# Reordered tail of the second layer norm: which feature blocks go first, and which PSUM tiles hold them ahead of time

A Trainium2 kernel in Tile, reviewed for correctness before it was run.

## The reference

~~~python
import jax, jax.numpy as jnp
from jax import lax
import numpy as np
D_MODEL = 2048
BATCH = 1
SEQ = 256
DEPTH = 1
DEC_BATCH = 8
DEC_SEQ = 4
PAST_LEN = 2048
PAGE_SIZE = 128
HEAD_DIM = 128
HEADS_PER_GROUP = 4
GROUPS = ((128, 1), (512, 4), (2048, 16))
N_GROUPS = 3
N_ATT_HEADS = N_GROUPS * HEADS_PER_GROUP
ATT_WIDTH = N_ATT_HEADS * HEAD_DIM
ATT_OUT = HEADS_PER_GROUP * HEAD_DIM
BAND = 128
ATT_SCALE = HEAD_DIM ** -0.5
Q_BLOCK = 128
D_CONV = D_MODEL
CONV_W = 3
D_FF = 5632
LN_EPS = 1e-5
ALPHA = (2.0 * DEPTH) ** 0.25
BETA = (8.0 * DEPTH) ** -0.25
kernel_name = 'hybrid_shortconv_dilated_swa_convffn_step'
def _proj_sizes():
    return (D_CONV, D_CONV, D_CONV, ATT_WIDTH, ATT_WIDTH, ATT_WIDTH, D_MODEL, D_MODEL)
def _split_points():
    pts, acc = [], 0
    for s in _proj_sizes()[:-1]:
        acc += s
        pts.append(acc)
    return pts
def _layernorm(x, g, b):
    xf = x.astype(jnp.float32)
    mu = jnp.mean(xf, axis=-1, keepdims=True)
    var = jnp.mean(jnp.square(xf - mu), axis=-1, keepdims=True)
    return ((xf - mu) * lax.rsqrt(var + LN_EPS) * g.astype(jnp.float32) + b.astype(jnp.float32)).astype(x.dtype)
def _causal_dwconv(u, prev, w):
    t = u.shape[1]
    up = jnp.concatenate([prev.astype(u.dtype), u], axis=1)
    y = sum(w[i] * up[:, i:i + t] for i in range(CONV_W))
    return y.astype(u.dtype), up[:, t:]
def _alibi_slopes():
    h = jnp.arange(1, N_ATT_HEADS + 1, dtype=jnp.float32)
    return jnp.exp2(-8.0 * h / N_ATT_HEADS).reshape(N_GROUPS, HEADS_PER_GROUP)
def _dilated_band_prompt(q, k, v, slopes, dil):
    n, s, h, dh = q.shape
    u = s // dil
    nblk = -(-u // Q_BLOCK)
    upad = nblk * Q_BLOCK
    def classes(a, front):
        a = a.reshape(n, u, dil, h, dh).transpose(0, 2, 1, 3, 4)
        return jnp.pad(a, ((0, 0), (0, 0), (front, upad - u), (0, 0), (0, 0)))
    qb = classes(q, 0).reshape(n, dil, nblk, Q_BLOCK, h, dh)
    def windows(a):
        a = classes(a, Q_BLOCK).reshape(n, dil, nblk + 1, Q_BLOCK, h, dh)
        return jnp.concatenate([a[:, :, :-1], a[:, :, 1:]], axis=3)
    kw, vw = windows(k), windows(v)
    qi = jnp.arange(Q_BLOCK)[:, None]
    kj = jnp.arange(2 * Q_BLOCK)[None, :]
    du = Q_BLOCK + qi - kj
    uk = jnp.arange(nblk)[:, None, None] * Q_BLOCK + kj[None] - Q_BLOCK
    valid = (du >= 0) & (du <= BAND) & (uk >= 0)
    bias = slopes[:, None, None] * (dil * du).astype(jnp.float32)[None]
    sc = jnp.einsum('nrbqhd,nrbkhd->nrbhqk', qb, kw).astype(jnp.float32) * ATT_SCALE - bias
    sc = jnp.where(valid[None, None, :, None], sc, -jnp.inf)
    m = jnp.max(sc, axis=-1, keepdims=True)
    p = jnp.exp(sc - m)
    den = jnp.sum(p, axis=-1, keepdims=True)
    o = jnp.einsum('nrbhqk,nrbkhd->nrbqhd', p / den, vw.astype(jnp.float32))
    lse = jnp.swapaxes((m + jnp.log(den))[..., 0], 3, 4)
    def back(a):
        a = a.reshape((n, dil, upad) + a.shape[4:])[:, :, :u]
        a = jnp.swapaxes(a, 1, 2)
        return a.reshape((n, s) + a.shape[3:])
    return back(o), back(lse)
def _dilated_band_sample(q, k_all, v_all, slopes, dil):
    t = q.shape[1]
    l = k_all.shape[1] - t
    j = jnp.arange(BAND + 1)
    idx = l + jnp.arange(t)[:, None] - dil * j[None, :]
    valid = idx >= 0
    idx = jnp.maximum(idx, 0)
    kg = k_all[:, idx]
    vg = v_all[:, idx]
    sc = jnp.einsum('nthd,ntjhd->nhtj', q, kg).astype(jnp.float32) * ATT_SCALE \
        - slopes[:, None, None] * (dil * j).astype(jnp.float32)
    sc = jnp.where(valid, sc, -jnp.inf)
    m = jnp.max(sc, axis=-1, keepdims=True)
    p = jnp.exp(sc - m)
    den = jnp.sum(p, axis=-1, keepdims=True)
    o = jnp.einsum('nhtj,ntjhd->nthd', p / den, vg.astype(jnp.float32))
    lse = jnp.swapaxes((m + jnp.log(den))[..., 0], 1, 2)
    return o, lse
def _layer(x, conv_mix_prev, kv_prev, conv_ffn_prev, w_in, w_conv_mix, w_branch_a, w_branch_b, w_out,
           ln1_g, ln1_b, w_up, w_conv_ffn, w_down, ln2_g, ln2_b):
    n, t, _ = x.shape
    z = jnp.einsum('ntd,de->nte', x, w_in)
    h, gate_b, gate_c, q, k, v, g_a, g_b = jnp.split(z, _split_points(), axis=-1)
    ya, conv_mix_new = _causal_dwconv(gate_c * h, conv_mix_prev, w_conv_mix)
    ya = gate_b * ya
    shp = (n, t, N_GROUPS, HEADS_PER_GROUP, HEAD_DIM)
    q, k, v = q.reshape(shp), k.reshape(shp), v.reshape(shp)
    slopes = _alibi_slopes()
    outs, lses, kv_new = [], [], []
    for g, (win, dil) in enumerate(GROUPS):
        kg, vg = k[:, :, g], v[:, :, g]
        if kv_prev is None:
            o, l = _dilated_band_prompt(q[:, :, g], kg, vg, slopes[g], dil)
        else:
            kg = jnp.concatenate([kv_prev[g][:, :, 0].astype(x.dtype), kg], axis=1)
            vg = jnp.concatenate([kv_prev[g][:, :, 1].astype(x.dtype), vg], axis=1)
            o, l = _dilated_band_sample(q[:, :, g], kg, vg, slopes[g], dil)
        keep = min(win, kg.shape[1])
        kv_new.append(jnp.stack([kg[:, kg.shape[1] - keep:], vg[:, vg.shape[1] - keep:]], axis=2))
        outs.append(o)
        lses.append(l)
    wg = jax.nn.softmax(jnp.stack(lses), axis=0)
    yb = jnp.einsum('gnth,gnthd->nthd', wg, jnp.stack(outs)).reshape(n, t, ATT_OUT).astype(x.dtype)
    mixed = jax.nn.sigmoid(g_a) * (ya @ w_branch_a) + jax.nn.sigmoid(g_b) * (yb @ w_branch_b)
    x1 = _layernorm(ALPHA * x + mixed @ w_out, ln1_g, ln1_b)
    a, b = jnp.split(x1 @ w_up, 2, axis=-1)
    a, conv_ffn_new = _causal_dwconv(a, conv_ffn_prev, w_conv_ffn)
    y = _layernorm(ALPHA * x1 + (jax.nn.silu(a) * b) @ w_down, ln2_g, ln2_b)
    return y, conv_mix_new, kv_new, conv_ffn_new
def setup_inputs(seed: int = 0) -> dict:
    key = jax.random.key(seed)
    ks = jax.random.split(key, 24)
    f32 = jnp.float32
    def nrm(k, shape, scale):
        return jax.random.normal(k, shape, f32) * scale
    col_scale = jnp.concatenate([jnp.full((sz,), sc, f32) for sz, sc in
                                 zip(_proj_sizes(), (BETA, 1.0, 1.0, 1.0, 1.0, BETA, 1.0, 1.0))])
    w_in = nrm(ks[0], (D_MODEL, sum(_proj_sizes())), D_MODEL ** -0.5) * col_scale
    kv_shape = lambda win: (DEC_BATCH, min(win, PAST_LEN), 2, HEADS_PER_GROUP, HEAD_DIM)
    return {
        'x_prompt': nrm(ks[1], (BATCH, SEQ, D_MODEL), 1.0),
        'x_sample': nrm(ks[2], (DEC_BATCH, DEC_SEQ, D_MODEL), 1.0),
        'state_conv_mix': nrm(ks[3], (DEC_BATCH, CONV_W - 1, D_CONV), 1.0),
        'cache_kv0': nrm(ks[4], kv_shape(GROUPS[0][0]), 1.0),
        'cache_kv1': nrm(ks[5], kv_shape(GROUPS[1][0]), 1.0),
        'cache_kv2': nrm(ks[6], kv_shape(GROUPS[2][0]), 1.0),
        'state_conv_ffn': nrm(ks[7], (DEC_BATCH, CONV_W - 1, D_FF), 1.0),
        'w_in': w_in,
        'w_conv_mix': nrm(ks[8], (CONV_W, D_CONV), CONV_W ** -0.5),
        'w_branch_a': nrm(ks[9], (D_CONV, D_MODEL), BETA * D_CONV ** -0.5),
        'w_branch_b': nrm(ks[10], (ATT_OUT, D_MODEL), BETA * ATT_OUT ** -0.5),
        'w_out': nrm(ks[11], (D_MODEL, D_MODEL), BETA * D_MODEL ** -0.5),
        'ln1_g': 1.0 + nrm(ks[12], (D_MODEL,), 0.02),
        'ln1_b': nrm(ks[13], (D_MODEL,), 0.02),
        'w_up': nrm(ks[14], (D_MODEL, 2 * D_FF), BETA * D_MODEL ** -0.5),
        'w_conv_ffn': nrm(ks[15], (CONV_W, D_FF), CONV_W ** -0.5),
        'w_down': nrm(ks[16], (D_FF, D_MODEL), BETA * D_FF ** -0.5),
        'ln2_g': 1.0 + nrm(ks[17], (D_MODEL,), 0.02),
        'ln2_b': nrm(ks[18], (D_MODEL,), 0.02),
    }
def reference(x_prompt, x_sample, state_conv_mix, cache_kv0, cache_kv1, cache_kv2, state_conv_ffn,
              w_in, w_conv_mix, w_branch_a, w_branch_b, w_out, ln1_g, ln1_b,
              w_up, w_conv_ffn, w_down, ln2_g, ln2_b):
    weights = (w_in, w_conv_mix, w_branch_a, w_branch_b, w_out, ln1_g, ln1_b,
               w_up, w_conv_ffn, w_down, ln2_g, ln2_b)
    nb = x_prompt.shape[0]
    zeros_mix = jnp.zeros((nb, CONV_W - 1, D_CONV), x_prompt.dtype)
    zeros_ffn = jnp.zeros((nb, CONV_W - 1, D_FF), x_prompt.dtype)
    y_prompt, cm_p, kv_p, cf_p = _layer(x_prompt, zeros_mix, None, zeros_ffn, *weights)
    y_sample, cm_s, kv_s, cf_s = _layer(x_sample, state_conv_mix, (cache_kv0, cache_kv1, cache_kv2),
                                        state_conv_ffn, *weights)
    return (y_prompt, y_sample, cm_p, kv_p[0], kv_p[1], kv_p[2], cf_p,
            cm_s, kv_s[0], kv_s[1], kv_s[2], cf_s)
_drawn_inputs = setup_inputs
def setup_inputs(seed=0):
    import zlib
    import numpy as np
    out = dict(_drawn_inputs(seed))
    spreads = {}
    factors = {'ln1_g': 7.991, 'ln1_b': 7.592, 'ln2_g': 8.015, 'ln2_b': 8.047}
    for name, (base, spread) in spreads.items():
        noise = np.random.default_rng([zlib.crc32(name.encode()), seed]).standard_normal(out[name].shape)
        drawn = base * np.exp(spread * noise) if base else spread * noise
        out[name] = __import__('jax').numpy.asarray(drawn.astype(out[name].dtype))
    for name, factor in factors.items():
        out[name] = (out[name] * factor).astype(out[name].dtype)
    return out
~~~

## The kernel before

This version passed the check below.

Parts that the change does not touch are left out, as marked.

~~~python
import math
from contextlib import ExitStack
import numpy as np
import concourse.bass as bass
import concourse.tile as tile
from concourse import mybir
from concourse._compat import with_exitstack
F32 = mybir.dt.float32
F32R = mybir.dt.float32r
AF = mybir.ActivationFunctionType
ALU = mybir.AluOpType
AX = mybir.AxisListType
PSUM = bass.MemoryType.PSUM
P = 128
D = 2048
KD = D // P
SEQ = 256
NB, NT = 8, 4
NS = NB * NT
T = SEQ + NS
H = T // 2
HG = H + 1
HX = 2 * HG + 2
FF = 5632
KF = FF // P
HK = KD // 2
THIRDS = (16, 16, 12)
NG, NH = 3, 4
DIL = (1, 4, 16)
BAND = 128
SCALE = P**-0.5
EPS = 1e-5
ALPHA = 2.0**0.25
UW = SEQ + 2 + NB * (NT + 2)
YW = UW - 2
BIG = 1e30
SW = NG * P + NG * NS
NC = 4
NI = SEQ // NC
NW = P // NC
NQ = P // 32
MB = 1 + 2 + 2
SLOPE = [[float(np.float32(2.0 ** (-8.0 * (g * NH + j + 1) / (NG * NH)))) for j in range(NH)] for g in range(NG)]
C_ID = 0
C_SB = C_ID + P
C_BM = C_SB + SW
C_TM = C_BM + NB * NS
C_M0 = C_TM + NT
C_M1 = C_M0 + NG * P
C_W = C_M1 + NG * 2 * P
R_WCM = 0
R_WCF = R_WCM + KD * 3
R_LN = R_WCF + KF * 3
R_SM = R_LN + 4 * KD
R_SF = R_SM + KD * 2 * NB
R_W = R_SF + KF * 2 * NB
NB_QKV = 3 * NG * NH
N_CT = 18
N_REST = 48
N_PIECE = 2
N_WARM = 17
PACE = 12, 13
LATER = 3
N_MOVES = 7
SUM_R = 0, 1, 2, 3
SUM_ALL = 4, 5, 6, 7, 12, 13, 14, 15
PLAIN = range(8, 12)
OUT_ORDER = (0, 2), (2, 2), (4, 2), (8, 2), (6, 2), (10, 2), (12, 2), (14, 2)
N_FILL = 3, 14
MEAN_HI, MEAN_LO, DEV_HI, DEV_LO = range(0, P, 32)
@with_exitstack
def layer_kernel(ctx: ExitStack, tc: tile.TileContext, ins, outs):
    nc = tc.nc
    pe, dve, act, pool, sp = nc.tensor, nc.vector, nc.scalar, nc.gpsimd, nc.sync
    big = ctx.enter_context(tc.tile_pool(name="big", bufs=1))
    wp = ctx.enter_context(tc.tile_pool(name="wp", bufs=3))
    wk = ctx.enter_context(tc.tile_pool(name="wk", bufs=2))
    ps = ctx.enter_context(tc.tile_pool(name="ps", bufs=5, space=PSUM))
    uid = [0]
    def nm(s):
        uid[0] += 1
        return f"{s}_{uid[0]}"
    def sb(pl, shape, tag, dt=F32, bufs=None):
        return pl.tile(shape, dt, tag=tag, name=nm(tag), bufs=bufs)
    def acc(half=H):
        return sb(ps, [P, half, 2], "acc")
    def h2(ap):
        return ap.rearrange("p (h a) -> p h a", h=2)
    def h3(ap):
        return ap.rearrange("p k (h a) -> p k h a", h=2)
    def t2(ap):
        return ap.rearrange("p (a h) -> p h a", h=2)
    def att(cols=512):
        return sb(ps, [P, cols], "att", bufs=2)
    def f32(ap):
        return ap.bitcast(F32)
    loads = [0]
    w_load = [None]
    steps_on = [False]
    no_sync = mybir.DependencyInfo(mybir.DependencyClass.NoSync, mybir.DependencyReason.DATA)
    def behind(i, after):
        tc.add_manual_dep(i.ins, after.ins.name, no_sync, reason="pace")
    copies = [(outs["o_rest"][n], ins["rest"][n]) for n in range(N_REST)]
    copies += [(outs["o_" + c][n], ins[c][n]) for n in range(N_CT) for c in ("ck", "cv")]
    def copy_rest(after):
        if copies:
            behind(sp.dma_start(*copies.pop()), after)
    w_split = []
    def half_block(st, k0, n):
        hi = sb(wp, [P, HK, P], "whi", F32R, bufs=4)
        lo = sb(wp, [P, HK, P], "wlo", F32R, bufs=4)
        w_split[:] = split(hi[:, :n, :], lo[:, :n, :], st[:, k0 : k0 + n, :])
        return hi, lo, n
    def weight_list():
        for b in range(3, NB_QKV + 3 * KD):
            yield ins["w_in"][b], KD
        for gate, w, nk in ((0, "w_a", KD), (KD, "w_b", NH)):
            for i in range(KD):
                yield ins["w_in"][NB_QKV + 3 * KD + gate + i], KD
                yield ins[w][i], nk
        for i in range(KD):
            yield ins["w_out"][i], KD
        f = wd = 0
        for nf in THIRDS:
            for _ in range(2 * nf):
                yield ins["w_up"][f], KD
                f += 1
            for _ in range(KD):
                yield ins["w_down"][wd : wd + nf * P * P].rearrange("(p c) -> p c", p=P), nf
                wd += nf * P * P
    w_left = weight_list()
    def prepare():
        src, nk = next(w_left, (None, 0))
        if nk == 0:
            return
        st = sb(wp, [P, KD, P], "wst")
        src = src.rearrange("p (k c) -> p k c", c=P)
        loads[0] += 1
        for k0 in range(0, nk, HK if loads[0] == 1 else nk):
            k = slice(k0, k0 + (HK if loads[0] == 1 else nk))
            d = sp.dma_start(st[:, k, :], src[:, k])
        n = loads[0]
        w_load[0] = d
        if n >= 20 and n % 10 in (0, 3, 7):
            copy_rest(d)
        w_ready.append([half_block(st, k0, min(HK, nk - k0)) for k0 in range(0, nk, HK)])
    last_mm = [None]
    prompt = [None, 0]
    soon, some_time = [], []
    def some_moves(n):
        for _ in range(n):
            for todo in (soon, some_time):
                if todo:
                    todo.pop(0)()
                    break
    def prompt_step():
        some_moves(N_MOVES)
        if prompt[0]:
            prompt[1] -= 1
            if prompt[1] <= 0:
                prompt[1] = next(prompt[0], None)
                if prompt[1] is None:
                    prompt[0] = None
    def product(x):
        w = w_ready.pop(0)
        if not w_ready:
            prepare()
        if steps_on[0]:
            next(steps, None)
        o = acc(x[0].shape[-1])
        mms(o, w, x)
        prompt_step()
        return o.rearrange("p a h -> p h a")
    def mms(out, w, x):
        nk = sum(n for _, _, n in w)
        k = 0
        for hi, lo, n in w:
            for c in range(n):
                xh_k, xl_k = (t[:, k].rearrange("p h a -> p a h") for t in x)
                pe.matmul(out, hi[:, c, :], xh_k, start=k == 0, stop=False)
                pe.matmul(out, hi[:, c, :], xl_k, start=False, stop=False)
                last_mm[0] = pe.matmul(out, lo[:, c, :], xh_k, start=False, stop=k == nk - 1)
                k += 1
    def split(hi, lo, src):
# ... lines 185 to 190 left out
    dve.memset(f32(zero), 0.0)
    o = sb(ps, [P, T], "acc")
    for _ in range(N_WARM):
        pe.matmul(o, zero[:, :P], zero, start=True, stop=True)
    xh = sb(big, [P, KD, HX], "xh", F32R)[:, :, : 2 * HG].rearrange("p k (h a) -> p k h a", h=2)
    xl = sb(big, [P, KD, HX], "xl", F32R)[:, :, : 2 * HG].rearrange("p k (h a) -> p k h a", h=2)
# ... lines 197 to 206 left out
    for k0 in range(0, KD, N_PIECE):
        k = slice(k0, k0 + N_PIECE)
        if k0 == N_PIECE:
            i_table = act.copy(sb(wk, [P, 2], "wgb", bufs=2), f32(zero[:, :2]))
        i_x = (act if k0 <= N_PIECE else sp).dma_start(xs[:, k], x_in[:, k])
        if k0 == N_PIECE:
            behind(i_x, i_table)
# ... lines 214 to 216 left out
    for k0 in range(0, KD, N_PIECE):
        k = slice(k0, k0 + N_PIECE)
        h = slice(k0 % HK, k0 % HK + N_PIECE)
        parts = (
            (xh[:, k, :, :H], xl[:, k, :, :H], xs[:, k].rearrange("p k (a h) -> p k h a", h=2)),
            (w_two_hi[:, :, k], w_two_lo[k0 // HK][:, :, h], w_two[:, :, k]),
            (w_one_hi[k0 // HK][:, h], w_one_lo[k0 // HK][:, h], w_one[:, k]),
        )
        for n, (hi, lo, src) in enumerate(parts):
            if k0 or n == 2:
                casts.append(act.copy(hi, src))
            else:
                for c in range(N_PIECE):
                    e = (slice(None),) * (1 + n) + (slice(c, c + 1),)
                    if n == 0:
                        casts.append(act.copy(hi[e], src[e]))
                    else:
                        rests.append(dve.tensor_copy(hi[e], src[e]))
        rests += [dve.tensor_tensor(lo, src, f32(hi), ALU.subtract) for hi, lo, src in parts]
    for row in (casts, rests):
        for before, i in zip(row, row[1:]):
# ... lines 238 to 240 left out
    def first_three():
        prepare()
        o = [acc() for _ in range(3)]
        def first_w(lo, b, k):
            if b < 2:
                return w_two_lo[k // HK][:, b, k % HK] if lo else w_two_hi[:, b, k]
            return (w_one_lo if lo else w_one_hi)[k // HK][:, k % HK]
        before = None
        for k0 in range(0, KD, N_PIECE):
            for term in range(3):
                for blocks in ((0, 1), (2,)):
                    for k in range(k0, k0 + N_PIECE):
                        xk = x[term == 1][:, k].rearrange("p h a -> p a h")
                        for b in blocks:
                            i = pe.matmul(
                                o[b], first_w(term == 2, b, k), xk,
                                start=k == 0 and term == 0, stop=k == KD - 1 and term == 2,
                            )
                            if before is not None:
                                behind(i, before)
                            before = i
# ... lines 262 to 316 left out
    def to_features(j):
        squares(o_squares, o_two)
        for c in range(NC):
            to = oT.rearrange("p (a h i c) -> p a c h i", a=2, h=2, c=NC // 2)[:, c % 2, c // 2]
            for d in range(0, P, 32):
                move(some_time, (c * 32, d), to[d : d + 32], o_squares[c * 32 : (c + 1) * 32, :, d : d + 32], True)
        some_time.append(lambda: split(h2(ybh[:, j])[:, :, :P], h2(ybl[:, j])[:, :, :P], h2(oT)))
    o_next = []
    def output_row():
        j, v, sums = o_next.pop()
        po = sb(ps, [P, SEQ], "acc")
        row = []
        for h in range(2):
            for b in range(2 + h):
                for c in range(NC):
                    at = slice(c * NW, (c + 1) * NW)
                    row.append(pe.matmul(
                        po[at, h * P : (h + 1) * P], sT[:, 2 * h + b, at], v[:, b if b <= h else 2 + c],
                        start=b == 0, stop=b == 1 + h,
                    ))
# ... lines 337 to 340 left out
    def squares(out, src):
        behind(dve.transpose(out, src), w_split[1])
    def move(todo, quadrants, out, src, on_dve=False):
        if len(set(quadrants)) == 1:
            pool.tensor_copy(out, src)
        elif on_dve:
            todo.append(lambda: behind(dve.tensor_copy(out, src), w_split[1]))
        else:
            todo.append(lambda: behind(act.copy(out, src), w_split[0]))
    def moved(out, src):
# ... lines 351 to 353 left out
    def prompt_attention(j, q, kT, vT):
        k_class = kT[:, :, :SEQ].rearrange("p g (i c) -> p g c i", c=NC)
        s3 = [att((2 + h) * P) for h in range(2)]
        row = [last_mm[0]]
        for h in range(2):
            near = (1 + h) * P
            for g in range(NG):
                for c in range(NC):
                    at = slice(c * NW, (c + 1) * NW)
                    keys, k = (slice(near + (g - 1) * NI, near + g * NI), k_class[:, g, c]) if g else (
                        slice(0, near), kT[:, 0, :near])
                    row.append(pe.matmul(
                        s3[h][at, keys], q[:, g, h * P + c * NW : h * P + (c + 1) * NW], k, start=True, stop=True
                    ))
        if o_next:
# ... lines 369 to 373 left out
        for h in range(2):
            near = (1 + h) * P
            for g in range(NG):
                at = slice(near + (g - 1) * NI, near + g * NI) if g else slice(0, near)
                dve.scalar_tensor_tensor(
                    s[h][:, at], m_far[:, h, g - 1] if g else m_near[h], -SLOPE[g][j] / SCALE, s3[h][:, at],
                    ALU.mult, ALU.add,
                )
# ... lines 382 to 413 left out
    def far_tile(tile, w, sums, b):
        n = NH // 2
        rows = slice(b * NT, (b + 1) * NT)
        for h in range(2):
            j = slice(h * n, (h + 1) * n)
            t = tile[:, h * n_half : (h + 1) * n_half]
            yield t, t, w[:, j, rows], sums[:, j, :, rows].rearrange("p j q t -> p j t q")
    def near_tile(tile, w, sums, t, b0):
        n = NB // 4
# ... lines 423 to 439 left out
    def folded(part):
        t, _, _, out = part
        behind(dve.tensor_reduce(
            out, t.rearrange("p (a b q c) -> p a b q c", a=out.shape[1], b=out.shape[2], c=32), AX.X, ALU.add,
            apply_transpose=True,
        ), w_split[1])
    def sample_steps():
# ... lines 447 to 461 left out
        def four_parts(out, sums, **flags):
            return [
                pe.matmul(by_row(out[q * 32 : (q + 1) * 32]), sel, sums[:, :, q], **flags) for q in range(NQ)
            ]
        ps_s = []
        def key_sums():
            pk = att(NG * P)
            row = []
            for g in range(NG):
                row += four_parts(pk[:, g * P : (g + 1) * P], sums_k[g], start=True, stop=True)
            ps_s.append(att(NG * NS))
            row += [
                pe.matmul(
                    ps_s[0][j * NS : (j + 1) * NS, k * NS : (k + 1) * NS], q_s[:, k, j, :],
                    k_s[:, k, j, :], start=True, stop=True,
                )
                for k in range(NG) for j in range(NH)
# ... lines 479 to 504 left out
        def new_output():
            p = att(P)
            in_a_row([last_mm[0]] + [
                pe.matmul(p[j * NS : (j + 1) * NS], sTn[:, j * NS : (j + 1) * NS], vn[:, j, :], start=True, stop=True)
                for j in range(NH)
            ])
            act.copy(o_sb, p)
        def output():
            po = att(P)
            row = [last_mm[0]]
            for g in range(NG):
# ... lines 516 to 518 left out
            split(*(h3(t)[:, :, :, P:] for t in (ybh, ybl)), oT.rearrange("p (j a h) -> p j h a", j=NH, h=2))
        for i, o in enumerate(range(0, P, 32)):
            if i == 1:
                dve.tensor_tensor(sel, ident[:, :32], ident[:, 32:64], ALU.add)
# ... lines 523 to 528 left out
        def load(which, n):
            tiles[which, n] = t = sb(wk, [P, 2048], "cache", bufs=3)
            behind(sp.dma_start(t, ins[which][n]), w_load[0])
        parts = {}
        def multiply(u, h, which, n, t):
            w, sums = (q_s, sums_k) if which == "ck" else (sT.rearrange("p g (j r) -> p g j r", j=NH), sums_v)
            if h:
                pass
            elif n < 2:
                parts[u] = list(near_tile(tiles[which, n], w[:, 0], sums[0], t, n * NB // 2))
            else:
                g, b = 1 + (n - 2) // NB, (n - 2) % NB
                parts[u] = list(far_tile(tiles[which, n], w[:, g], sums[g], b))
            weighted(parts[u][h], h == 1)
        def fold(u, h):
            folded(parts[u][h])
        near = [(n, t) for n in range(2) for t in range(NT)]
        far = [(n, 0) for n in range(2, N_CT)]
        u = 0
        now = LATER
        for which, order in (("ck", far + near), ("cv", near + far)):
            for i, (n, t) in enumerate(order):
                for h in range(2):
                    when = now + (2 * i + h) * PACE[0] // PACE[1]
# ... lines 553 to 576 left out
    for j in range(NH):
        for g in range(NG):
            q = (q_first.pop(0) if q_first else product(x)).rearrange("p h a -> p (a h)")
            act.copy(
                q_all[:, j, g].rearrange("p (h c i) -> p h c i", h=2, c=NC),
# ... lines 582 to 586 left out
            elif j == 1:
                for dst, src in ((prm, ins["prm"]),) if g else ((cst, ins["cst"][:, :C_BM]),):
                    behind(sp.dma_start(dst, src), w_load[0])
            steps_on[0] = j * NG + g >= NH * NG - 1 - LATER
# ... lines 591 to 622 left out
    def gated(out, y, o, add=None):
        yt = y[:, SEQ : SEQ + NB * (NT + 2)].rearrange("p (b r) -> p b r", b=NB)
        for a, b, c in zip(of_halves(h2(out)), of_tokens(y[:, :SEQ], yt[:, :, 2:]), of_halves(o)):
            if add is None:
                dve.tensor_tensor(a, b, c, ALU.mult)
            elif len(a.shape) == 3:
                dve.scalar_tensor_tensor(a, c, add, b, ALU.add, ALU.mult)
            else:
                for h in range(2):
                    dve.scalar_tensor_tensor(a[:, h], c[:, h], add, b[:, h], ALU.add, ALU.mult)
# ... lines 633 to 653 left out
        pg = product(x)
        sg = sb(wk, [P, T], "h", bufs=2)
        act.activation(h2(sg), pg, AF.Sigmoid)
        o = product((h3(yah), h3(yal)))
        dve.tensor_tensor(h2(ma[:, i]), h2(sg), o, ALU.mult)
    for _ in steps:
        pass
    steps_on[0] = False
    mxh = sb(big, [P, KD, T], "yah", F32R)
    mxl = sb(big, [P, KD, T], "yal", F32R)
    for i in range(KD):
        pg = product(x)
        sg = sb(wk, [P, T], "h", bufs=2)
        act.activation(h2(sg), pg, AF.Sigmoid)
        o = product((h3(ybh), h3(ybl)))
        m = sb(wk, [P, T], "ya", bufs=2)
        dve.tensor_tensor(h2(m), h2(sg), o, ALU.mult)
        pool.tensor_tensor(m, m, ma[:, i], ALU.add)
        split(mxh[:, i], mxl[:, i], m)
    dd = sb(big, [P, KD, T], "dd")
    lw = sb(wk, [P, 7, T], "cache", bufs=3)
    class Norm:
        def __init__(self, g, b, tail):
            self.g, self.b, self.tail = g, b, tail
            self.s1, self.s2, self.c = (lw[:, k] for k in range(3))
        def first(self, d):
            hi = sb(wk, [P, T], "ya", F32R, bufs=2)
            act.copy(hi, d)
            p = att(T)
            pe.matmul(p, ones_p, hi, start=True, stop=True)
            act.copy(h2(self.c) if self.tail else self.c, t2(p) if self.tail else p)
            dve.tensor_tensor(d, d, p, ALU.subtract)
        def add(self, i, d):
            last = i == KD - 1
            q = self.s2 if i == 0 else sb(wk, [P, T], "cy", bufs=2)
            act.activation(q, d, AF.Square)
            i_sum = None
            if i == 0:
                i_sum = pool.tensor_copy(self.s1, d)
            elif not last or not self.tail:
                pool.tensor_tensor(self.s1, self.s1, d, ALU.add)
                i_sum = pool.tensor_tensor(self.s2, self.s2, q, ALU.add)
            if i == KD - 2:
                act.activation(lw[:, 3, 0:1], q[:, 0:1], AF.Abs_reciprocal_sqrt)
            if i == KD - 1 - self.tail:
                self.w = w = sb(big, [P, 4, T], "ybl", F32R)
                split(w[:, 0:2], w[:, 2:4], lw[:, 0:2])
            if last:
                p = self.p1, self.p2 = att(T), att(T)
                row = [last_mm[0]]
                for k in range(4):
                    row.append(
                        pe.matmul(p[k % 2], ones_d, self.w[:, k], start=k < 2, stop=k >= 2 and not self.tail)
                    )
                if self.tail:
                    row += [pe.matmul(o, f32(ones_d), e, start=False, stop=True) for o, e in zip(p, (d, q))]
                in_a_row(row)
                last_mm[0] = row[-1]
            return i_sum
        def at(self, c, i):
            return prm[:, c + i : c + i + 1]
        def finish(self):
            mu, v, r, t = (lw[:, k] for k in range(3, 7))
            act.copy(mu, self.p1)
            act.activation(t, self.p1, AF.Square)
            dve.scalar_tensor_tensor(v, self.p2, EPS, t, ALU.add, ALU.subtract)
            act.activation(r, v, AF.Abs_reciprocal_sqrt)
            dve.tensor_tensor(t, r, r, ALU.mult)
            dve.scalar_tensor_tensor(t, t, -0.5, v, ALU.mult, ALU.mult)
            dve.scalar_tensor_tensor(r, t, 1.5, r, ALU.add, ALU.mult)
            dve.scalar_tensor_tensor(mu, mu, -1.0, r, ALU.mult, ALU.mult)
            self.r, self.nmr = r, mu
        def factors(self, w):
            g, b = (prm[:, c : c + KD] for c in (self.g, self.b))
            n = KD // 4
            for i in range(0, KD, n):
                k = slice(i, i + n)
                f = sb(wk, [P, n, P], "sw", F32R, bufs=1)
                pool.memset(f32(f), 0.0)
                act.activation(f[:, :, MEAN_HI], g[:, k], AF.Copy, scale=-1.0)
                act.activation(f[:, :, MEAN_LO], g[:, k], AF.Copy, scale=-1.0)
                dve.scalar_tensor_tensor(
                    f[:, :, MEAN_HI + 1], g[:, k], -1.0, f32(f[:, :, MEAN_HI]), ALU.mult, ALU.subtract
                )
                act.copy(f[:, :, DEV_HI], b[:, k])
                act.copy(f[:, :, DEV_LO], b[:, k])
                dve.tensor_tensor(f[:, :, DEV_HI + 1], b[:, k], f32(f[:, :, DEV_HI]), ALU.subtract)
                yield
                p = att(n * P).rearrange("p (k c) -> p k c", k=n)
                for _ in turned(p, f32(f)):
                    pass
                yield
                act.copy(w[:, k], p)
        def prepare(self, i, d, hi, lo):
            return act.activation(hi, d, AF.Copy, scale=self.at(self.g, i)), dve.scalar_tensor_tensor(
                lo, d, self.at(self.g, i), f32(hi), ALU.mult, ALU.subtract
            )
        def finish_out(self, dh, dl, d_plain, w, rows, d_last, g_last, y, out):
            mu, t, r = (lw[:, k] for k in range(2, 5))
            mean, v = self.p1, self.p2
            r0 = sb(ps, [P, T], "acc")
            in_act = [act.activation(t, mean, AF.Square), act.copy(mu, mean)]
            def lower(at, src):
                return dve.tensor_tensor(rows[at : at + 32], src[at : at + 32], f32(rows[at : at + 32]), ALU.subtract)
            in_act.append(act.copy(rows[: MEAN_LO + 32], mean[: MEAN_LO + 32]))
            in_dve = [dve.scalar_tensor_tensor(v, v, EPS, t, ALU.add, ALU.subtract)]
            in_dve.append(lower(MEAN_LO, mean))
            in_act.append(act.activation(r0, v, AF.Abs_reciprocal_sqrt))
            in_act.append(act.activation(t, r0, AF.Square))
            in_dve.append(dve.scalar_tensor_tensor(t, t, -0.5, v, ALU.mult, ALU.mult))
            in_dve.append(dve.scalar_tensor_tensor(r, t, 1.5, r0, ALU.add, ALU.mult))
            in_pe = [last_mm[0]]
            idle = sb(ps, [P, T], "long", bufs=1)
            def fill(n):
                in_pe.extend(pe.matmul(idle, ident_r, dh[:, 0], start=True, stop=True) for _ in range(n))
            def parts(i):
                o = sb(ps, [P, T], "acc")
                if i == KD - 1:
                    in_pe.append(pe.matmul(o, g_last, d_last, start=True, stop=False))
                else:
                    in_pe.append(pe.matmul(o, ident_r, dh[:, i], start=True, stop=False))
                    in_pe.append(pe.matmul(o, ident_r, dl[:, i], start=False, stop=False))
                return o
            def product_r(i, o):
                in_dve.append(dve.tensor_tensor(y[:, i], o, r, ALU.mult))
            early = [(i, parts(i)) for i in SUM_R]
            fill(N_FILL[0])
            in_pe += [pe.matmul(o, w[:, i], rows, start=False, stop=True) for i, o in early]
            fill(N_FILL[1])
            dev = mean
            in_dve.append(dve.tensor_tensor(dev, v, r, ALU.mult))
            in_act.append(act.copy(rows[DEV_HI:], dev[DEV_HI:]))
            for n, (i, o) in enumerate(early):
                if n == 2:
                    in_dve.append(lower(DEV_LO, dev))
                product_r(i, o)
            late = []
            for n, i in enumerate(SUM_ALL):
                late.append((i, parts(i)))
                if n >= 3:
                    i, o = late[n - 3]
                    in_pe.append(pe.matmul(o, w[:, i], rows, start=False, stop=True))
                    product_r(i, o)
            for i, o in late[-3:]:
                in_pe.append(pe.matmul(o, w[:, i], rows, start=False, stop=True))
                product_r(i, o)
            in_pool = []
            for b, op in ((mu, ALU.subtract), (r, ALU.mult)):
                for k0 in range(0, len(PLAIN), 2):
                    k = d_plain[:, k0 : k0 + 2]
                    in_pool.append(pool.tensor_tensor(k, k, b.unsqueeze(1).broadcast_to([P, 2, T]), op))
            for k0, n in OUT_ORDER:
                for i in range(k0, k0 + n):
                    if i in SUM_R:
                        in_act.append(act.activation(y[:, i], y[:, i], AF.Identity, bias=self.at(self.b, i)))
                    elif i in PLAIN:
                        in_act.append(act.activation(
                            y[:, i], d_plain[:, i - PLAIN[0]], AF.Identity, bias=self.at(self.b, i),
                            scale=self.at(self.g, i),
                        ))
                sp.dma_start(out[:, k0 : k0 + n, :], y[:, k0 : k0 + n, :])
            for row in (in_act, in_dve, in_pool, in_pe):
                in_a_row(row)
    n1 = Norm(R_LN, R_LN + KD, False)
    for i in range(KD):
        o = product((h3(mxh), h3(mxl)))
        xf = sb(wk, [P, T], "h", bufs=2)
        pool.tensor_tensor(h2(xf), f32(x[0][:, i]), f32(x[1][:, i]), ALU.add)
        if i == 0:
            dve.scalar_tensor_tensor(h2(dd[:, i]), h2(xf), ALPHA, o, ALU.mult, ALU.add)
            n1.first(dd[:, i])
            for c in range(2):
                split(xh[:, :, c, H], xl[:, :, c, H], prm[:, R_LN + c * KD : R_LN + (c + 1) * KD])
        else:
            dve.scalar_tensor_tensor(xf, xf, ALPHA, n1.c, ALU.mult, ALU.subtract)
            dve.tensor_tensor(h2(dd[:, i]), h2(xf), o, ALU.add)
        act.activation(x[0][:, i], h2(dd[:, i]), AF.Copy, scale=n1.at(n1.g, i))
        dve.scalar_tensor_tensor(
            x[1][:, i], h2(dd[:, i]), n1.at(n1.g, i), f32(x[0][:, i]), ALU.mult, ALU.subtract
        )
        n1.add(i, dd[:, i])
    n1.finish()
    def normed(o):
        w = sb(wk, [P, 2], "wgb", bufs=2)
        act.copy(w, o[:, :, H])
        t = sb(wk, [P, T], "h", bufs=2)
        dve.tensor_tensor(h2(t), o[:, :, :H], h2(n1.r), ALU.mult)
        dve.scalar_tensor_tensor(t, n1.nmr, w[:, 0:1], t, ALU.mult, ALU.add)
        return h2(t), w[:, 1:2]
    cf = sb(big, [P, KF, 2 + 2 * NB], "qk_s")
    f = 0
    n2 = Norm(R_LN + 2 * KD, R_LN + 3 * KD, True)
    n2_w = sb(wk, [P, KD, P], "cache", F32R, bufs=3)
    factors = n2.factors(n2_w)
    ident_r = sb(big, [P, P], "v_s", F32R)
    act.copy(ident_r, ident)
    sums = []
    for part, nf in enumerate(THIRDS):
        gh = sb(big, [P, KD, T], "yah", F32R)
        gl = sb(big, [P, KD, T], "yal", F32R)
        for k in range(nf):
            pa = product(x_gb if part == 0 else x)
            u = sb(wk, [P, UW + 2], "u", bufs=2)
            up, us = conv_in(u[:, :UW], R_SF + f * 2 * NB)
            if part == 0:
                pa, b1 = normed(pa)
                for a, b in zip(of_tokens(up, us), of_halves(pa)):
                    act.activation(a, b, AF.Identity, bias=b1)
            else:
                for a, b in zip(of_tokens(up, us), of_halves(pa)):
                    act.copy(a, b)
            i_rows = last_rows(cf[:, f], u[:, :UW])
            y = conv(u, R_WCF + f * 3)
            act.activation(y, y, AF.Silu)
            pb = product(x_gb if part == 0 else x)
            gf = sb(wk, [P, T], "ya", bufs=2)
            if part == 0:
                gated(gf, y, *normed(pb))
            else:
                gated(gf, y, pb)
            last_split = split(gh[:, k], gl[:, k], gf)
            f += 1
            if part == 1:
                next(factors, None)
            if part == 0:
                with tc.issue_after(i_rows.ins):
                    pool.tensor_tensor(dd[:, k], dd[:, k], n1.r, ALU.mult)
                    pool.tensor_tensor(dd[:, k], dd[:, k], n1.nmr, ALU.add)
                act.activation(dd[:, k], dd[:, k], AF.Identity, bias=n1.at(n1.b, k), scale=n1.at(n1.g, k))
        if f == KF:
            sp.dma_start(outs["o_cf"].rearrange("p (k r) -> p k r", k=KF), cf)
        if f == KF:
            dh, dl = (sb(big, [P, KD, T], n, F32R) for n in ("xh", "xl"))
            n2_rows = sb(big, [P, T], "ybh", F32R)
            pool.memset(f32(n2_rows[DEV_HI:]), 0.0)
            g_last = sb(wk, [P, P], "ya", bufs=2)
            act.activation(g_last, ident, AF.Copy, scale=n2.at(n2.g, KD - 1))
            d_plain = sb(wk, [P, len(PLAIN), T], "sw", bufs=1)
        for i in range(KD):
            o = product((h3(gh), h3(gl)))
            if part == 0:
                for i_x, *before in zip(split(x[0][:, i], x[1][:, i], h2(dd[:, i])), last_split, w_split):
                    for b in before:
                        behind(i_x, b)
                dve.scalar_tensor_tensor(h2(dd[:, i]), h2(dd[:, i]), ALPHA, o, ALU.mult, ALU.add)
            elif f < KF:
                dve.tensor_tensor(h2(dd[:, i]), h2(dd[:, i]), o, ALU.add)
            else:
                if i > 0:
                    i_c = pool.tensor_tensor(dd[:, i], dd[:, i], n2.c, ALU.subtract)
                    if i > 2:
                        behind(i_c, sums[i - 3])
                by_sum = i not in PLAIN
                d = sb(wk, [P, T], "h", bufs=2) if by_sum else d_plain[:, i - PLAIN[0]]
                dve.tensor_tensor(
                    d.rearrange("p (a h) -> p a h", h=2), dd[:, i].rearrange("p (h a) -> p a h", h=2),
                    o.rearrange("p h a -> p a h"), ALU.add,
                )
                if i == 0:
                    n2.first(d)
                sums.append(n2.add(i, d))
                if by_sum and i < KD - 1:
# ... lines 916 to 919 left out
def _constants():
# ... lines 921 to 931 left out
    for g in range(NG):
        i = np.arange(P)
        if g == 0:
            dist = P + rt[:, None] - i[None, :]
            ok = dist <= BAND
        else:
            dist = np.broadcast_to(DIL[g] * (P - i)[None, :], (P, P))
            ok = np.ones((P, P), bool)
# ... lines 940 to 942 left out
        dist = rt[:, None] - kt[None, :]
        ok = (rb[:, None] == kb[None, :]) & ((dist >= 0) if g == 0 else (dist == 0))
        v = -slopes[g][rj][:, None] * dist * DIL[g] / SCALE
        c[:, C_SB + NG * P + g * NS : C_SB + NG * P + (g + 1) * NS] = np.where(ok, v, -BIG)
# ... lines 947 to 950 left out
def _blocks(w, order=None):
    k, n = w.shape
    b = w.reshape(k // P, P, n // P, P).transpose(2, 1, 0, 3)
    if order is not None:
        b = b[order]
    return np.ascontiguousarray(b).reshape(-1, P, k)
# ... lines 957 to 1023 left out
def _collect(r):
    y = r["o_y"].reshape(P, KD, T).transpose(2, 1, 0).reshape(T, D)
    def rows(o, k):
        o = o.reshape(P, k, 2 + 2 * NB).transpose(2, 1, 0).reshape(2 + 2 * NB, k * P)
        return o[:2].reshape(1, 2, k * P), o[2:].reshape(NB, 2, k * P)
    cm_p, cm_s = rows(r["o_cm"], KD)
    cf_p, cf_s = rows(r["o_cf"], KF)
    kv = np.stack([r[n].reshape(NH, P, NG, T).transpose(2, 3, 0, 1) for n in ("o_k", "o_v")], axis=2)
    new = kv[:, SEQ:].reshape(NG, NB, NT, 2, NH, P)
# ... lines 1033 to 1047 left out
    )
    kv_s = [np.concatenate([o[:, NT:], new[g]], axis=1) for g, o in enumerate((old0, old1, old2))]
    return (
        y[:SEQ].reshape(1, SEQ, D),
# ... lines 1052 to 1063 left out
def kernel(**inputs):
    import concourse.bacc as bacc
    from concourse.bass_utils import run_bass_kernel_spmd
    nc = bacc.Bacc("TRN2", target_bir_lowering=False, num_devices=1)
    arrays, ins, outs = {}, {}, {}
    for name, a in _lay_out(inputs).items():
        a = np.ascontiguousarray(a)
        arrays[f"in_{name}"] = a
        ins[name] = nc.dram_tensor(f"in_{name}", a.shape, F32, kind="ExternalInput").ap()
    for name, shape in _shapes().items():
        outs[name] = nc.dram_tensor(f"out_{name}", shape, F32, kind="ExternalOutput").ap()
    with tile.TileContext(nc, schedule_with_timeline_sim=True) as tc:
        layer_kernel(tc, ins, outs)
    r = run_bass_kernel_spmd(nc, [arrays], core_ids=[0]).results[0]
# ... lines 1078 to 1080 left out
~~~

## The change

The change shortens the end of the kernel, where the last layer norm is finished and the result stored. Block 15 is taken first, and five of the eight late blocks have their first matmuls issued before the deviation rows are ready, in the freed `att`, `long` and `acc` PSUM slots, so the PE does useful work in place of most of the filler matmuls. The deviation moves from PSUM to a free row of `lw` so that the mean's bank can be used again early. Completions are then issued in pairs while the remaining blocks are started, and the stores follow the new order.

~~~diff
--- before.py
+++ after.py
@@ -62,12 +62,13 @@
 PACE = 12, 13
 LATER = 3
 N_MOVES = 7
 SUM_R = 0, 1, 2, 3
-SUM_ALL = 4, 5, 6, 7, 12, 13, 14, 15
+SUM_ALL = 15, 4, 5, 6, 7, 12, 13, 14
+AHEAD = 5
 PLAIN = range(8, 12)
-OUT_ORDER = (0, 2), (2, 2), (4, 2), (8, 2), (6, 2), (10, 2), (12, 2), (14, 2)
-N_FILL = 3, 14
+OUT_ORDER = (0, 2), (2, 2), (4, 2), (8, 2), (6, 2), (15, 1), (10, 2), (12, 2), (14, 1)
+N_FILL = 3, 4, 4
 MEAN_HI, MEAN_LO, DEV_HI, DEV_LO = range(0, P, 32)
 @with_exitstack
 def layer_kernel(ctx: ExitStack, tc: tile.TileContext, ins, outs):
     nc = tc.nc
@@ -765,10 +766,10 @@
             in_pe = [last_mm[0]]
             idle = sb(ps, [P, T], "long", bufs=1)
             def fill(n):
                 in_pe.extend(pe.matmul(idle, ident_r, dh[:, 0], start=True, stop=True) for _ in range(n))
-            def parts(i):
-                o = sb(ps, [P, T], "acc")
+            def parts(i, o=None):
+                o = sb(ps, [P, T], "acc") if o is None else o
                 if i == KD - 1:
                     in_pe.append(pe.matmul(o, g_last, d_last, start=True, stop=False))
                 else:
                     in_pe.append(pe.matmul(o, ident_r, dh[:, i], start=True, stop=False))
@@ -778,26 +779,33 @@
                 in_dve.append(dve.tensor_tensor(y[:, i], o, r, ALU.mult))
             early = [(i, parts(i)) for i in SUM_R]
             fill(N_FILL[0])
             in_pe += [pe.matmul(o, w[:, i], rows, start=False, stop=True) for i, o in early]
-            fill(N_FILL[1])
-            dev = mean
+            dev = lw[:, 5]
             in_dve.append(dve.tensor_tensor(dev, v, r, ALU.mult))
             in_act.append(act.copy(rows[DEV_HI:], dev[DEV_HI:]))
             for n, (i, o) in enumerate(early):
                 if n == 2:
                     in_dve.append(lower(DEV_LO, dev))
                 product_r(i, o)
-            late = []
-            for n, i in enumerate(SUM_ALL):
-                late.append((i, parts(i)))
-                if n >= 3:
-                    i, o = late[n - 3]
-                    in_pe.append(pe.matmul(o, w[:, i], rows, start=False, stop=True))
-                    product_r(i, o)
-            for i, o in late[-3:]:
+            def complete(i, o):
                 in_pe.append(pe.matmul(o, w[:, i], rows, start=False, stop=True))
                 product_r(i, o)
+            late = [(SUM_ALL[0], parts(SUM_ALL[0], att(T)))]
+            fill(N_FILL[1])
+            late.append((SUM_ALL[1], parts(SUM_ALL[1], sb(ps, [P, T], "long", bufs=1))))
+            late.append((SUM_ALL[2], parts(SUM_ALL[2])))
+            late += [(i, parts(i)) for i in SUM_ALL[3:AHEAD]]
+            n_done = 2
+            for i, o in late[:n_done]:
+                complete(i, o)
+            for i in SUM_ALL[AHEAD:]:
+                for o in late[n_done : n_done + 2]:
+                    complete(*o)
+                n_done += 2
+                late.append((i, parts(i)))
+            for o in late[n_done:]:
+                complete(*o)
             in_pool = []
             for b, op in ((mu, ALU.subtract), (r, ALU.mult)):
                 for k0 in range(0, len(PLAIN), 2):
                     k = d_plain[:, k0 : k0 + 2]
~~~

## The check

The check is the build for the chip, then a run in the instruction-level simulator with its race detector on. The run must end, and the outputs must be finite and agree with the reference within bounds. The ways it can end:

A. it passes
B. a data race: two accesses to the same memory (SBUF, PSUM or DRAM) that nothing orders, a PSUM bank conflict among them
C. a semaphore race: a wait that different increments can meet, or an increment or clear that is not ordered with a wait and can change what the wait sees
D. deadlock or hang: instructions wait on each other for ever, whether the build finds the cycle, the simulator stops, or the run times out
E. NaN or inf turns up in an output or on the way
F. wrong values: finite, but they differ from the reference by more than the check allows
G. a read of memory that was never written or still holds another tile's data, or an access out of bounds
H. the build refuses the kernel: no space, an operand or instruction that the hardware rules do not allow, or a check of the builder such as low-precision accumulation
I. the chip stops the program with an error

## The review, before the run

The riskiest place is the new bookkeeping of `late` and `n_done`, because `complete(i, o)` is the only code that adds the `w[:, i]` term and writes `y[:, i]` for a block in `SUM_ALL`.

**Trip count.** `SUM_ALL` is `15, 4, 5, 6, 7, 12, 13, 14` and `AHEAD` is 5. Before the loop `late` holds indices 0 to 4, which are blocks 15, 4, 5, 6 and 7. Indices 0 and 1 are completed, so `n_done` is 2. The loop over `SUM_ALL[AHEAD:]` has three trips:
- For block 12, `late[2:4]` completes 5 and 6. `n_done` becomes 4 and 12 is appended at index 5.
- For block 13, `late[4:6]` completes 7 and 12. `n_done` becomes 6 and 13 is appended at index 6.
- For block 14, `late[6:8]` contains only index 6, so only 13 is completed. `n_done += 2` still makes it 8, and 14 is appended at index 7.

The closing `for o in late[n_done:]` is `late[8:]`, which is empty. Block 14 gets its two `ident_r` matmuls, but no `w[:, 14]` matmul with `stop=True` and no `product_r(14, o)`. The counter moves by two where the slice yielded one.

**Consequence.** `OUT_ORDER` still contains `(14, 1)`, so `sp.dma_start(out[:, k0 : k0 + n, :], y[:, k0 : k0 + n, :])` reads `y[:, 14]`. Block 14 is in neither `SUM_R` nor `PLAIN`, so no activation writes it either. Nothing in `finish_out` writes that column.

The symptom depends on what the call passes as `y`, and the call is among the omitted lines. If `y` is a fresh tile over a used slot such as `yah`, column 14 still belongs to the earlier tile and the simulator refuses the read. If `y` is `dd`, the column holds finite values from before the norm, in half order, and the comparison fails. The separate `y` argument, beside direct use of `lw` by closure, leans towards a fresh tile.

**PSUM slots.** The tags take 5 + 2 + 1 = 8 banks.
- `p1` and `p2` hold both `att` slots. The new `att(T)` for block 15 needs `mean` released; its last reader is now `lower(MEAN_LO, mean)`, issued earlier. This is safe.
- The new `long` tile follows the last `fill`, so `idle` can be released. `N_FILL[2]` is unused in the code shown, which is harmless.
- The five `acc` slots hold `r0` and the four early blocks. Blocks 5, 6, 7, 12 and 13 follow `r0` and products 0 to 3. Block 14 follows product 5, whose completion is already issued. No cycle.

**Engine order.** In `in_dve`, `dev`, products 0 and 1, `lower(DEV_LO, dev)` and products 2 and 3 all precede the late products. `in_pe` has every completion after its own parts. The lists passed to `in_a_row` agree with the data dependencies.

**`dev = lw[:, 5]`.** That row was `n1.r`, last read in part 0 of the FFN. `mu`, `t` and `r` are rows 2, 3 and 4, so nothing overlaps. In `lower(DEV_LO, dev)` both SBUF inputs now start at partition 96, which meets the same-quadrant rule on the Trainium skill's page "VectorE: DVE Perf Modes".

**`rows`.** The early matmuls read the zeroed `DEV` rows and precede `act.copy(rows[DEV_HI:], dev[DEV_HI:])` in the code, so Tile orders that write after them.

**Accumulation groups.** Each block's group sits alone in its bank: `start=True` on its first matmul, `stop=True` on its `w[:, i]` matmul. Only block 14's group stays open, and its tile is never read.

**Store order.** The entries of `OUT_ORDER` cover all 16 blocks exactly once.

The place that deserves the least trust is `n_done += 2` with the final `late[n_done:]`; it drops block 14.

Chances: A 2%, B 1%, C 0.5%, D 2%, E 4%, F 32%, G 55%, H 3%, I 0.5%.

Forecast: G

## The result

The version failed with a data race.

~~~text
RaceCondition: Single-core race (core 0)
READ(yah_2247_20345) without proper synchronization with prior op WRITE(yah_7_93) that updates DMAHW5_49 to 48, but this READ only waited on DMAHW5_49 >= 32. Both are SDMA packets (numbered per (queue, engine) ring, over the whole run, in the order their producers registered them): prior is packets on HWDGE queue of SP (qSPDynamicHW) engines 0,1,2,3,4,5,6,7,8,9,10,11,12,13,14,15 (#19 on engine 0); current is packets on HWDGE queue of SP (qSPDynamicHW) engines 0,1,2,3,4,5,6,7,8,9,10,11,12,13,14,15 (#26 on engine 0): same ring (engine 0), but no packet from #19 up to (not including) #26 carries  [cut]
Prior Instruction I-126 :  SP DMACopy wait:S[DMAHW5_49]>=32 out=[dt.float32@yah_7_93_set+4032:[[4608, 128], [1, 576]]] in=[dt.float32@in_x_set+4032:[[4608, 128], [1, 576]]] queue=qSPDynamicHW mode=Copy oob_is_err=True cce_op=AluOpType.bypass single_packet=False ant_dge_precooked=True  update:S[DMAHW5_49]+=16
Current Instruction I-20444 :  SP DMACopy wait:S[DMAHW4_49]>=48 out=[dt.float32@out_o_y_set+4032:[[4608, 128], [1, 288]]] in=[dt.float32@yah_2247_20345_set+4032:[[4608, 128], [1, 288]]] queue=qSPDynamicHW mode=Copy oob_is_err=True cce_op=AluOpType.bypass single_packet=False ant_dge_precooked=True  update:S[DMAHW4_49]+=16
~~~

## The repair

A later version passed the same check. Against the failing version:

~~~diff
--- before.py
+++ after.py
@@ -61,19 +61,19 @@
 N_WARM = 17
 PACE = 12, 13
 LATER = 3
 N_MOVES = 7
 SUM_R = 0, 1, 2, 3
 SUM_ALL = 15, 4, 5, 6, 7, 12, 13, 14
 AHEAD = 5
 PLAIN = range(8, 12)
 OUT_ORDER = (0, 2), (2, 2), (4, 2), (8, 2), (6, 2), (15, 1), (10, 2), (12, 2), (14, 1)
-N_FILL = 3, 4, 4
+N_FILL = 3, 4
 MEAN_HI, MEAN_LO, DEV_HI, DEV_LO = range(0, P, 32)
 @with_exitstack
 def layer_kernel(ctx: ExitStack, tc: tile.TileContext, ins, outs):
     nc = tc.nc
     pe, dve, act, pool, sp = nc.tensor, nc.vector, nc.scalar, nc.gpsimd, nc.sync
     big = ctx.enter_context(tc.tile_pool(name="big", bufs=1))
     wp = ctx.enter_context(tc.tile_pool(name="wp", bufs=3))
     wk = ctx.enter_context(tc.tile_pool(name="wk", bufs=2))
     ps = ctx.enter_context(tc.tile_pool(name="ps", bufs=5, space=PSUM))
@@ -789,28 +789,24 @@
                 product_r(i, o)
             def complete(i, o):
                 in_pe.append(pe.matmul(o, w[:, i], rows, start=False, stop=True))
                 product_r(i, o)
             late = [(SUM_ALL[0], parts(SUM_ALL[0], att(T)))]
             fill(N_FILL[1])
             late.append((SUM_ALL[1], parts(SUM_ALL[1], sb(ps, [P, T], "long", bufs=1))))
             late.append((SUM_ALL[2], parts(SUM_ALL[2])))
             late += [(i, parts(i)) for i in SUM_ALL[3:AHEAD]]
-            n_done = 2
-            for i, o in late[:n_done]:
-                complete(i, o)
-            for i in SUM_ALL[AHEAD:]:
-                for o in late[n_done : n_done + 2]:
-                    complete(*o)
-                n_done += 2
+            for o in late[: AHEAD - 1]:
+                complete(*o)
+            for n, i in enumerate(SUM_ALL[AHEAD:], AHEAD - 1):
                 late.append((i, parts(i)))
-            for o in late[n_done:]:
-                complete(*o)
+                complete(*late[n])
+            complete(*late[-1])
             in_pool = []
             for b, op in ((mu, ALU.subtract), (r, ALU.mult)):
                 for k0 in range(0, len(PLAIN), 2):
                     k = d_plain[:, k0 : k0 + 2]
                     in_pool.append(pool.tensor_tensor(k, k, b.unsqueeze(1).broadcast_to([P, 2, T]), op))
             for k0, n in OUT_ORDER:
                 for i in range(k0, k0 + n):
                     if i in SUM_R:
                         in_act.append(act.activation(y[:, i], y[:, i], AF.Identity, bias=self.at(self.b, i)))
~~~

## Which parts matter

Each of these was run through the same check:

- only the part of the repair at lines 70 to 70 (from `N_FILL = 3, 4, 4`) of the failing version: failed with a data race, as before
- only the part of the repair at lines 798 to 807 (from `n_done = 2`) of the failing version: passed the check

## Why

**Cause.** The fault is the counter in these lines of `finish_out`:

`for o in late[n_done : n_done + 2]:`
`n_done += 2`
`for o in late[n_done:]:`

`SUM_ALL` has eight blocks and `AHEAD` is 5, so `late` starts with blocks 15, 4, 5, 6, 7. Two are completed and `n_done` is 2. The three trips run as follows:
- Block 12: the slice `late[2:4]` completes 5 and 6. `n_done` becomes 4 and 12 is appended.
- Block 13: `late[4:6]` completes 7 and 12. `n_done` becomes 6 and 13 is appended.
- Block 14: `late` has seven entries, so `late[6:8]` yields only 13. `n_done` still becomes 8, then 14 is appended at index 7.

The last loop reads `late[8:]`, which is empty. `complete` never runs for block 14, so its `w[:, i]` matmul and its `product_r` are missing. Block 14 is in neither `SUM_R` nor `PLAIN`, so no activation writes `y[:, 14]`. `OUT_ORDER` still stores `(14, 1)`.

**How the message arises.** The flagged store has offset 4032 and length 288. 4032 / 288 = 14, so it is exactly the store of block 14. Its source is `yah_2247_20345`, a fresh tile under the tag `yah`.

Tile derives waits from the recorded writers of a tile, and this column has none. The one wait printed on the store is `wait:S[DMAHW4_49]>=48`, on the DMA semaphore it also updates; no wait on a compute engine is printed. Nothing therefore held the store to its place at the end, and the message shows it near the start of the run: on engine 0 of SP's ring it is #26 and the write it races with is #19, and it waits for a count of only 48, while `prepare` issues nearly 300 weight loads on SP. That write is the load from `in_x` into `yah_7_93`, at offset 4032 and length 576, blocks 14 and 15. It raises `DMAHW5_49` to 48 where only 32 was waited for. A real writer of column 14 in the new tile would have given the store a wait on that writer.

**Repair.** The new loop completes `late[: AHEAD - 1]`, which is blocks 15, 4, 5 and 6. The trips then complete `late[4]`, `late[5]` and `late[6]`, which are 7, 12 and 13. Finally `complete(*late[-1])` does 14. Each block is completed once and `y[:, 14]` has a producer. This is a cure: the missing value is computed. The runs agree: the loop change alone passed.

`N_FILL = 3, 4` has nothing to do with the fault. The third entry is read nowhere in the code shown, and that part alone failed as before.

A smaller repair would be `n_done = min(n_done + 2, len(late))` in place of `n_done += 2`, giving 4, 6 and 7, so that `late[7:]` holds block 14 (not run).

**Not settled.** The message is cut, and the schedule itself is not printed; the early place of the store is read from the packet numbers and the wait counts. No run shows what would be reported with the race detector off.

## On a chip

Yes: no instruction computes block 14, so features 1792 to 1919 of `y` would be stored from whatever the `yah` slot held. By the packet numbers the store is issued soon after the load of `x` into that slot, so that is probably block 14 of the input, or older bytes where the load has not landed. The named overlap matters there: by the Trainium skill's page "DMA: Bandwidth & Descriptors", a DMA that reads what an earlier DMA writes can see stale data even on one queue. This rests on the code and the message, and no chip run is shown.

## The review in hindsight

The review found the cause exactly: "The counter moves by two where the slice yielded one", and from it the missing write of `y[:, 14]`. It chose G at 55% and gave B 1%, so the letter was wrong.

The step that went wrong is "column 14 still belongs to the earlier tile and the simulator refuses the read". The guess of a fresh tile over `yah` was right, as the tool's tile name shows. What was assumed unchecked is that the store would run at its place at the end of the kernel, and that the stale-read refusal would be the first thing to report.

The review asked who writes column 14 but not what orders its store. Tile makes waits from a tile's access history, so a region with no writer gives its reader no wait on any producer and leaves the scheduler free to issue it early. With the race detector on, a store of a reused slot without a producer is also a candidate for a race, and that could be argued from `sp.dma_start(out[:, k0 : k0 + n, :], y[:, k0 : k0 + n, :])` and the missing writer. It should have raised B well above 1%. That the slot was first filled by the load of `x` is in lines left out, so the particular pair could not be foreseen.

Its remark that `N_FILL[2]` is unused and harmless was confirmed by the run of the loop change alone, which passed with the third entry still in place.

## What to carry to other kernels

When a loop consumes a list in fixed-size slices while appending to it, advance the counter by the number of items the slice really gave, and walk the last trip with actual indices. Then check that every block in the store list has a writer on some path.
An output region that nothing writes leaves its store without a wait on any producer and free to be issued early, so under Tile the missing computation can first appear as a data race against an old user of the slot. When a race names a tile from long before, decode the offset into a block number and look for a missing writer before adding synchronisation.
